# A change to a kernel

A Trainium2 kernel in raw Bass. Each change is traced through the code before it is run; then its result is given, and at the end why.

## The inputs

From the reference program:

~~~python
D_MODEL = 1024
BATCH = 1
SEQ = 512
DEPTH = 2
HEAD_DIM = 64
N_HEADS = D_MODEL // HEAD_DIM
D_FF = 4 * D_MODEL
DECAY_LORA = 64
AAA_LORA = 64
GATE_LORA = 160
N_SHIFT_MIX = 6
BLOCK_Q = 128
N_A_LAYERS = DEPTH // 2
N_B_LAYERS = DEPTH - N_A_LAYERS
NORM_EPS = 1e-6
GN_EPS = 64e-5
DEPTH_2 = 1
M_HEADS = 4
M_HEAD_DIM = 128
M_WIDTH = M_HEADS * M_HEAD_DIM
M_CHUNK = 128
CONV_WIDTH = 4
N_HEADS_2 = 8
N_KV_GROUPS = 2
N_REP = N_HEADS_2 // N_KV_GROUPS
N_HEAD_DIM = 64
N_WIDTH = N_HEADS_2 * N_HEAD_DIM
N_KV_WIDTH = N_KV_GROUPS * N_HEAD_DIM
CMP_BLOCK = 32
CMP_STRIDE = 16
CMP_HIDDEN = 2 * N_HEAD_DIM
SEL_BLOCK = 64
SEL_TOPK = 16
WINDOW = 512
NSA_Q_BLOCK = 64
REL_BUCKETS = 32
REL_MAX_DIST = 1024
N_BRANCH = 2
BRANCH_WIDTH = 512
D_FF_2 = -(-8 * D_MODEL // (3 * 256)) * 256
RMS_EPS = 1e-6
BIG = 1e9
IN_SIZES = (M_WIDTH, M_WIDTH, M_WIDTH, M_WIDTH, M_HEADS, M_HEADS,
            N_WIDTH, 6 * N_KV_WIDTH, 3 * N_HEADS_2, N_BRANCH * D_MODEL)
D_IN_TOTAL = sum(IN_SIZES)
def setup_inputs(seed=0):
    out = dict(first_inputs(seed))
    for name, value in second_inputs(seed + 1).items():
        if name != "x":
            out[name + "_2"] = value
    return out
def setup_inputs(seed=0):
    import zlib
    import numpy as np
    out = dict(_drawn_inputs(seed))
    spreads = {}
    factors = {'rwkv_w1': 8.0,
     'rwkv_w2': 8.0,
     'rwkv_a0': 4.129,
     'rwkv_a1': 4.284,
     'rwkv_a2': 4.305,
     'rwkv_k_k': 4.366,
     'rwkv_k_a': 3.219,
     'rwkv_lnx_w': 3.779,
     'rwkv_lnx_b': 8.0,
     'kv_norm_g': 4.382,
     'k_norm_g': 7.987,
     'attn_norm_g': 8.0,
     'q_norm_g': 8.0,
     'g_norm_mix_2': 7.857,
     'b_in_2': 3.533,
     'g_mlstm_head_2': 33.513,
     'pe_cmp_2': 5.161,
     'g_norm_ffn_2': 13.249,
     'g_final_2': 22.945}
    for name, (base, spread) in spreads.items():
        noise = np.random.default_rng([zlib.crc32(name.encode()), seed]).standard_normal(out[name].shape)
        drawn = base * np.exp(spread * noise) if base else spread * noise
        out[name] = __import__('jax').numpy.asarray(drawn.astype(out[name].dtype))
    for name, factor in factors.items():
        out[name] = (out[name] * factor).astype(out[name].dtype)
    return out
~~~

## The kernel

This version passes the check below. Parts that the changes do not touch are left out, as marked.

~~~python
import math
from contextlib import ExitStack
import numpy as np
import concourse.bass as bass
from concourse import mybir
from concourse.alu_op_type import AluOpType as ALU
ACT = mybir.ActivationFunctionType
F32 = mybir.dt.float32
F32R = mybir.dt.float32r
AX_X = mybir.AxisListType.X
P = 128
T = 512
D = 1024
KD = D // P
NT = T // P
# ... lines 16 to 23 left out
MQ, MK, MV, MO, MI, MF, NQ, NKV, NG, MERGE = 0, 512, 1024, 1536, 2048, 2052, 2056, 2568, 3336, 3360
N_CMP = (T - 32) // 16 + 1
REL_N = 1023
IDENT, ONES, HALFMEAN, FLIP, CAUSAL_NEG, LATE_POS, AFTER, FROM, LEVEL = 0, 1, 2, 3, 4, 5, 6, 7, 8
SLOTS = 4
# ... lines 29 to 71 left out
def build(nc, a, out, scratch):
    ctx = ExitStack()
    with ctx:
        def sb(name, shape):
            return ctx.enter_context(nc.sbuf_tensor(name, shape, F32))
        def sem(name):
            return ctx.enter_context(nc.semaphore(name))
        slabs_at = -(-nc.sbuf_base // 32) * 32
        SL = sb("slabs", [P, 9, KD, T])
        SR = nc.alloc_sbuf_tensor_at("slabs_rounded", [P, 9, KD, T], F32R, offset=slabs_at)
        slab = [SL[:, i] for i in range(9)]
        ring = sb("ring", [P, SLOTS, KD, 256])
        cmat = sb("cmat", [P, 22, P])
        PK = sb("PK", [P, 3 * P])
        T1, T2, T3, T4 = (sb(f"T{i}", [P, T]) for i in (1, 2, 3, 4))
        ar_at = -(-nc.sbuf_base // 32) * 32
        AR = sb("AR", [P, NT, 2, P])
        AR_rounded = nc.alloc_sbuf_tensor_at("AR_rounded", [P, NT * 2 * P], F32R, offset=ar_at)
        BK = sb("BK", [P, 2, T])
# ... lines 91 to 94 left out
        small = sb("small", [P, 64])
# ... lines 96 to 101 left out
        def par(name, i=0):
            r = rows[name][0] + i
            return PK[:, r:r + 1]
# ... lines 105 to 108 left out
        S0, S1, S2, S3, S4, S5, S6, S7, S8 = slab
        rstd = T4
        def flat(s):
            return s[:].rearrange("p k t -> p (k t)")
        stream = []
        pairs = {}
        ends = []
# ... lines 116 to 126 left out
        def add_pair(name, k_tiles, parts_of, halves=False):
            j = n_pairs[0]
            if name in pairs and pairs[name][0] + pairs[name][1] == j:
                pairs[name] = (pairs[name][0], pairs[name][1] + 1)
            else:
                pairs[name] = (j, 1)
            mine = []
            for k0 in range(0, k_tiles, KD):
                nk = min(KD, k_tiles - k0)
                mine.append((chunk(parts_of(k0, nk), nk), k0, nk))
                if halves:
                    split[mine[-1][0]] = len(split)
            pair_chunks.append(mine)
            ends.append(len(stream))
            n_pairs[0] += 1
        def cols(w, c0, n=256):
            return lambda k0, nk: [(0, w[k0 * P:(k0 + nk) * P, c0:c0 + n].rearrange("(k p) n -> p k n", p=P))]
        def gemm_plan(name, w, k_tiles, c0, n, halves=False):
            for i in range(n // 256):
                add_pair(name, k_tiles, cols(w, c0 + 256 * i), halves)
# ... lines 147 to 170 left out
        w_in = a["w_in_2"][0]
# ... lines 172 to 185 left out
        add_pair("ksw", KD, two(NKV + 256, NKV + 512))
        add_pair("vsw", KD, two(NKV + 384, NKV + 640))
        w_br = a["w_branch_2"][0]
        def branch_cols(n, c0):
            if n == 0:
                return lambda k0, nk: [(0, w_br[0][:, c0:c0 + 256].rearrange("(k p) n -> p k n", p=P))]
# ... lines 192 to 200 stand in the diff
            if kind == "in":
                for i in ffn_part[q]:
                    add_pair(f"gate_{i}", KD, cols(a["w_gate_2"][0], 256 * i), True)
                    add_pair(f"up_{i}", KD, cols(a["w_up_2"][0], 256 * i), True)
            else:
                gemm_plan(f"down{q}", a["w_down_2"][0][D * q:D * q + 256 * len(ffn_part[q]), :],
# ... lines 207 to 220 left out
        def split_range(name0, name1):
            first = split[pair_chunks[pairs[name0][0]][0][0]]
            last = split[pair_chunks[sum(pairs[name1]) - 1][-1][0]]
            return first, last
        s_const, s_x, s_par, s_lora, s_ffw, s_small_w, s_sel, s_cmp, s_bias = (
            sem(n) for n in ("const_loaded", "x_loaded", "params_loaded", "lora_loaded", "fgate_w_loaded",
                             "small_w_loaded", "sel_loaded", "cmp_w_loaded", "bias_rows_loaded"))
        s_oh, s_relst, s_hankel, s_wz = (sem(n) for n in ("onehot_loaded", "rel_stored", "hankel_loaded",
                                                          "small_w_zeroed"))
        slot_loaded = [sem(f"slot{i}_loaded") for i in range(SLOTS)]
        chunk_done = sem("chunk_multiplied")
        evacuated = [sem(f"pair_evacuated{i}") for i in range(2)]
        pe_t, pe_tc = sem("turned"), sem("turned_copied")
        norm_sq, norm_mm, norm_root, norm_out = (sem(n) for n in ("norm_squared", "norm_summed", "norm_rooted",
                                                                  "norm_written"))
        dchain, achain = sem("vector_chain"), sem("scalar_chain")
        mix_ready, lora1, lora1_out, lora2 = (sem(n) for n in ("mix_written", "lora1_done",
                                                                         "lora1_evacuated", "lora2_done"))
        lora2_out = sem("lora2_evacuated")
        setup_done = sem("setup_done")
        (p_kk, p_sq, p_c, p_exp, p_fm, p_x, p_xc, p_d, p_dc, p_t, p_tc, p_i, p_it, p_ic, p_ns,
         p_r, p_rc, p_sa, p_sac, p_st, p_stc, p_y, p_yc, p_cen2, p_out) = (
            sem("rwkv_" + n) for n in (
# ... lines 244 to 247 left out
        aux_filled = sem("aux_filled")
        aux_evac = [sem(f"aux_evacuated{i}") for i in range(2)]
        (h_sq, h_mm, h_rt, h_out) = (sem("headnorm_" + n) for n in ("squared", "summed", "rooted", "written"))
        (f_mm, f_rows, f_row2, f_cum) = (sem("fgate_" + n) for n in ("product", "rows", "row_parts", "summed"))
        (a_cb, a_cbc, a_s, a_l, a_e, a_p, a_t, a_tc, a_pv, a_o) = (
            sem("attn_" + n) for n in ("rowbias", "rowbias_copied", "scores", "logits", "exp", "probs", "turned",
                                       "turned_copied", "pv", "out_copied"))
        a_olo, f_w = sem("attn_out_split"), sem("fgate_w_split")
        (m_conv, m_silu, m_rows, m_rowx, m_rowd, m_gt, m_gtc) = (
            sem("mlstm_" + n) for n in ("conv", "silu", "rows", "row_parts", "row_done", "g_turned", "g_columns"))
        (m_b, m_bd, m_e, m_kt, m_pd, m_cn, m_cnd, m_num, m_hq, m_rms, m_rt, m_y) = (
            sem("mlstm_" + n) for n in ("bcast", "exponent", "exps", "kq", "probs", "state", "state_updated", "num",
                                        "h_squared", "rms", "rooted", "y"))
        (c_mm, c_hid, c_out, c_outc, z_row, z_rowc, z_flip, z_flipc) = (
            sem(n) for n in ("cmp_hidden", "cmp_silu", "cmp_out", "cmp_copied", "rel_row", "rel_row_copied",
                             "rel_flip", "rel_bias_ready"))
        w_hi, w_lo = sem("weights_hi"), sem("weights_lo")
        norm_h, norm_hi, hidden_lo = sem("norm_value"), sem("norm_hi"), sem("hidden_lo")
        q_zeroed = sem("query_halves_zeroed")
        m_kscaled = sem("mlstm_keys_scaled")
# ... lines 268 to 273 stand in the diff
        T5, T6 = rflat[:, 0:512], rflat[:, 512:1024]
        MT2, M0, M1, MTF, XX = (rflat[:, 1024 * i:1024 * (i + 1)].rearrange("p (u n) -> p u n", u=8)
                                for i in range(1, 6))
        NS = rflat[:, 6144:8192].rearrange("p (b u n) -> p b u n", b=2, u=8)
        KT = AR[:].rearrange("p c w t -> p (c w t)").rearrange("p (b t) -> p b t", b=2)
        lw1 = flat(S7)[:, 0:512].rearrange("p (k n) -> p k n", k=KD)
        la1 = flat(S7)[:, 512:1024].rearrange("p (k n) -> p k n", k=KD)
        lg1 = flat(S7)[:, 1024:2304].rearrange("p (k n) -> p k n", k=KD)
        lw2 = flat(S7)[0:64, 2304:3328]
# ... lines 283 to 288 stand in the diff
        HID_LO = [SR[:, 4], SR[:, 6]]
        w_hi_buf, w_lo_buf, w_hi_buf_o, w_lo_buf_o = (
            SR[:, i].rearrange("p k t -> p (k t)").rearrange("p (b k n) -> p b k n", b=2, k=KD) for i in (7, 8, 1, 2))
        def weights_split(ci):
            first, last = split_range("fox_o", "fox_o")
            hi, lo = (w_hi_buf_o, w_lo_buf_o) if first <= ci <= last else (w_hi_buf, w_lo_buf)
            return hi[:, ci % 2], lo[:, ci % 2]
        wff = RT[:].rearrange("p (k n) -> p k n", k=KD)
        WFF_HI, WFF_LO = (AR_rounded[:, 128 * i:128 * (i + 1)].rearrange("p (k n) -> p k n", k=KD) for i in range(2))
        KV_IN, Q_IN, FOX_OUT = [SR[:, 1], SR[:, 2]], [SR[:, 5], SR[:, 6]], [SR[:, 7], SR[:, 5]]
        fb = small[0:16, 24:25]
        sel = flat(S8)[0:16, 0:2048]
# ... lines 301 to 310 stand in the diff
        ones = mat(ONES)
        halfmean = mat(HALFMEAN)
        fox_units = []
        for e in range(KD):
            for hh in range(2):
                h = 2 * e + hh
                for tq in range(NT):
                    w = P * (tq + 1)
                    fox_units.append(dict(
                        q=QZ[hh][:, e, tq * P:tq * P + P], k=S3[:, e, 0:w], mask=True, w=w,
                        bias=CB[:, h % 2, 0:w], gate=None, clamp=False,
# ... lines 322 to 328 left out
        MVT = flat(S4)[:, 0:2048].rearrange("p (t n) -> p t n", t=NT)
# ... lines 330 to 332 left out
        KS = S5[:, 6, :]
        KW = S5[:, 7, :]
# ... lines 335 to 340 stand in the diff
        GC = sb("GC", [P, NT, 4])
        DC = sb("DC", [P, NT])
        PEH = sb("PEH", [P, 2])
        late = cmat[:, LEVEL:LEVEL + 14, :].rearrange("p a b -> p (a b)")
        RSI, REM, SELM, BVS = late[0:4, 0:512], late[0:4, 512:1024], late[0:4, 1024:1536], late[:, 1536:1792]
        GR, RI, RG, RMU = S6[0:24, 0, :], S6[0:4, 1, :], S6[0:4, 2, :], S6[0:4, 3, :]
# ... lines 347 to 361 left out
        for r in range(4):
            for g in range(2):
                h = 4 * g + r
                for tq in range(NT):
                    for b, br in enumerate(("cmp", "sel", "win")):
# ... lines 367 to 369 left out
                        if br == "cmp":
                            y0 = 415 - P * tq
                            bias = Z[h][:, y0:y0 + 16 * (N_CMP - 1) + 1:16]
                            v = [VC[0:N_CMP, g, :]]
                        else:
                            bias = Z[h][:, 384 - P * tq:512]
                            off = (0 if br == "sel" else 128) + 64 * g
                            v = [VSW[:, s, off:off + 64] for s in range(tq + 1)]
                        nsa_units.append(dict(
# ... lines 379 to 382 left out
                            ends_e=(g == 1 and tq == NT - 1 and b == 2)))
        NF, NN = len(fox_units), len(nsa_units)
        aux_n = {}
        for it in range(KD + 2):
            for name in ("ssq", "bon", "b0", "b1", "b2", "b3", "mean", "k0", "k1", "k2", "k3", "var",
                         "t0", "t1", "t2"):
                e = it - 2 if name in ("mean", "var") else it
                if 0 <= e < KD:
# ... lines 391 to 398 stand in the diff
                eng.wait_ge(evacuated[j % 2], j // 2 + 1)
        chunk_of = {ci: g for g, ci in split.items()}
# ... lines 401 to 414 left out
        def _(sp):
            for g, dmas in enumerate(loads):
                if g >= SLOTS and g - SLOTS in split:
                    sp.wait_ge(w_lo, split[g - SLOTS] + 1)
                elif g >= SLOTS:
                    sp.wait_ge(chunk_done, g - SLOTS + 1)
                if g == pair_chunks[pairs["rwkv_o"][0]][0][0]:
                    sp.wait_ge(p_out, KD)
                for dst, src in dmas:
                    sp.dma_start(dst, src).then_inc(slot_loaded[g % SLOTS], 16)
# ... lines 425 to 430 left out
        def _(pool):
            def load(dst, src, s):
                pool.dma_start(dst, src).then_inc(s, 16)
            def split_lo(name0, name1):
                split_lo_chunks(*split_range(name0, name1))
            def split_lo_chunks(first, last):
                for ci in range(first, last + 1):
                    g = chunk_of[ci]
                    nk = stream[g][2]
                    hi, lo = weights_split(ci)
                    pool.wait_ge(w_hi, ci + 1)
                    nc.gpsimd.tensor_tensor(lo[:, 0:nk], ring[:, g % SLOTS, 0:nk], hi[:, 0:nk].bitcast(F32),
                                            ALU.subtract).then_inc(w_lo, 1)
# ... lines 444 to 508 left out
            nc.gpsimd.memset(S2[64:128, :, :], 0.0).then_inc(q_zeroed, 1)
# ... lines 510 to 513 left out
            for e in range(0, KD, 2):
                pool.wait_ge(h_out, KD + e + 2)
                nc.gpsimd.memset(S1[0:64, e:e + 2, :], 0.0).then_inc(q_zeroed, 1)
# ... lines 517 to 543 left out
            hank = bass.AP(scratch.tensor, 0, [[1, P], [1024, 8], [1, 512]])
            load(HK, hank, s_hankel)
            pair_wait(pool, "kvc")
# ... lines 547 to 552 stand in the diff
            def gemm(name, rhs, tm=False, pair=None):
                first, n = pairs[name]
                for j in range(first, first + n) if pair is None else (first + pair,):
                    if j >= 2:
                        pe.wait_ge(evacuated[j % 2], j // 2)
                    b = 2 * (j % 2)
                    last_k = pair_chunks[j][-1][1] + pair_chunks[j][-1][2] - 1
                    for g, k0, nk in pair_chunks[j]:
                        pe.wait_ge(slot_loaded[g % SLOTS], landed[g])
                        w = ring[:, g % SLOTS]
                        if tm:
                            for t in range(NT):
                                for k in range(nk):
                                    mm = pe.matmul(bank[b + t // 2][:, 256 * (t % 2):256 * (t % 2) + 256],
                                                   rhs(k)[:, t * P:(t + 1) * P], w[:, k, :],
                                                   start=(k == 0), stop=(k == nk - 1))
                        else:
                            for half in range(2):
                                for k in range(nk):
                                    mm = pe.matmul(bank[b + half][:], w[:, k, half * P:(half + 1) * P], rhs(k0 + k),
                                                   start=(k0 + k == 0), stop=(k0 + k == last_k))
                        mm.then_inc(chunk_done, 1)
            def gemm_split(name, rhs, ready=None, tm=False, pair=None):
                first, n = pairs[name]
                for j in range(first, first + n) if pair is None else (first + pair,):
                    if j >= 2:
                        pe.wait_ge(evacuated[j % 2], j // 2)
                    b = 2 * (j % 2)
                    (g, k0, nk), = pair_chunks[j]
                    w_hi_of, w_lo_of = weights_split(split[g])
                    pe.wait_ge(w_lo, split[g] + 1)
                    if tm:
                        for t in range(NT):
                            o = bank[b + t // 2][:, 256 * (t % 2):256 * (t % 2) + 256]
                            for k in range(nk):
                                hi, lo = (x[:, t * P:(t + 1) * P] for x in rhs(k))
                                pe.matmul(o, hi, w_hi_of[:, k], start=(k == 0), stop=False)
                                pe.matmul(o, hi, w_lo_of[:, k], start=False, stop=False)
                                mm = pe.matmul(o, lo, w_hi_of[:, k], start=False, stop=(k == nk - 1))
                        mm.then_inc(chunk_done, 1)
                        continue
                    for half in range(2):
                        h = slice(half * P, (half + 1) * P)
                        for k in range(nk):
                            if ready is not None and j == first and half == 0:
                                ready(k)
                            hi, lo = rhs(k)
                            pe.matmul(bank[b + half][:], w_hi_of[:, k, h], hi, start=(k == 0), stop=False)
                            pe.matmul(bank[b + half][:], w_hi_of[:, k, h], lo, start=False, stop=False)
                            mm = pe.matmul(bank[b + half][:], w_lo_of[:, k, h], hi, start=False, stop=(k == nk - 1))
                    mm.then_inc(chunk_done, 1)
# ... lines 604 to 627 left out
            for i in range(3):
# ... lines 629 to 638 left out
                for e in range(KD):
# ... lines 640 to 646 left out
                        mm = pe.matmul(o, lg2b[:, e * P:(e + 1) * P], LH[0:32, 1, :], start=False, stop=True)
                    mm.then_inc(lora2, 1)
# ... lines 649 to 655 stand in the diff
                    pe.wait_ge(aux_evac[n % 2], n // 2)
                return bank[4 + n % 2]
# ... lines 658 to 802 left out
            def head_norm(n):
# ... lines 804 to 806 left out
                pe.matmul(bank[4 + n % 2][:], halfmean, (T1, T2)[n % 2][:], start=True, stop=True).then_inc(h_mm, 1)
# ... lines 808 to 810 left out
            gemm_split("fk", kv_in, lambda k: pe.wait_ge(norm_out, OUT_BEFORE["kv"] - 2 * KD + k + 1))
# ... lines 812 to 816 left out
            for k in range(KD):
                hi, lo = kv_in(k)
# ... lines 819 to 823 left out
            for i in range(5):
                if i < 4:
                    gemm_split("fq", q_in, pair=i)
                if i >= 1:
                    head_norm(KD + 2 * i - 2)
                    head_norm(KD + 2 * i - 1)
# ... lines 830 to 836 stand in the diff
                            pe.wait_ge(s_sel, 16)
                            pe.matmul(bank[2][:], sel[:, 0:P], NC, start=True, stop=True).then_inc(a_cb, 1)
# ... lines 839 to 843 left out
                        if i >= NS:
                            pe.wait_ge(a_l, base + i - NS + 1)
                        s = bank[s_banks[i % NS]]
                        mm = pe.matmul(s[:, 0:u["w"]], u["q"], u["k"], start=True, stop=not u["mask"])
# ... lines 848 to 868 stand in the diff
                            pe.wait_ge(o_sem, o_base + u["e"] - 1)
                        K = N_CMP if u["w"] == N_CMP else P
# ... lines 871 to 873 left out
                        mm.then_inc(a_pv, 1)
# ... lines 875 to 877 left out
            gemm_split("fox_o", lambda k: tuple(x[:, k] for x in FOX_OUT), lambda k: pe.wait_ge(a_olo, k + 1))
# ... lines 879 to 881 left out
            u1 = lambda k: S1[:, k, :]
# ... lines 883 to 889 left out
            mm.then_inc(z_flip, 1)
            pe.transpose(bank[5][:, 0:32], PEC, ident[0:32, 0:32]).then_inc(c_mm, 1)
# ... lines 892 to 926 left out
            for h in range(4):
# ... lines 928 to 963 left out
                pe.matmul(bank[4][:], ones, T2[:], start=True, stop=True).then_inc(m_rms, 1)
# ... lines 965 to 971 left out
            pe.wait_ge(m_y, 4)
            for h in range(8):
                if h >= 2:
                    pe.wait_ge(z_flipc, h - 1)
                pe.matmul(bank[6 + h % 2][:], mat(FLIP), HK[:, h, :], start=True, stop=True).then_inc(z_flip, 1)
            pe.wait_ge(z_flipc, 8)
# ... lines 978 to 989 stand in the diff
                    for i in ffn_part[q]:
                        gemm_split(f"gate_{i}", h_of, normed("ffn") if i == 0 else None)
                        gemm_split(f"up_{i}", h_of)
                else:
                    pair_wait(pe, f"up_{ffn_part[q][-1]}")
                    gemm_split(f"down{q}", hidden_of(q))
# ... lines 996 to 1007 left out
        def _(act):
            count = [0]
            A = nc.scalar.activation
            def link(ins):
                count[0] += 1
                ins.then_inc(achain, 1)
                act.wait_ge(achain, count[0])
            def evac(name, op, pair=None):
                first, n = pairs[name]
                for i in range(n) if pair is None else (pair,):
                    j = first + i
                    act.wait_ge(chunk_done, ends[j])
# ... lines 1020 to 1133 left out
            def split_hi(upto, last):
                while at[0] <= min(upto, last):
                    ci = at[0]
                    g = chunk_of[ci]
                    nk = stream[g][2]
                    act.wait_ge(slot_loaded[g % SLOTS], landed[g])
                    if ci >= 2:
                        act.wait_ge(chunk_done, chunk_of[ci - 2] + 1)
                    A(weights_split(ci)[0][:, 0:nk], ring[:, g % SLOTS, 0:nk], ACT.Copy).then_inc(w_hi, 1)
                    at[0] += 1
# ... lines 1144 to 1186 left out
            for i in range(4):
# ... lines 1188 to 1191 left out
                act.wait_ge(chunk_done, ends[j])
# ... lines 1193 to 1203 left out
            A(FPLUS, FPLUS, ACT.Ln, bias=one1[0:16]).then_inc(f_rows, 1)
# ... lines 1205 to 1213 left out
                    head_root(KD + 2 * i - 2)
                    head_root(KD + 2 * i - 1)
# ... lines 1216 to 1237 stand in the diff
                            act.wait_ge(a_pv, base + n - 2)
# ... lines 1239 to 1249 stand in the diff
            attention(fox_units, 0, Pb, PTb, 0)
            for i in range(4):
                act.wait_ge(chunk_done, chunk_of[first_o + i] + 1)
                split_hi(first_o + i + 2, last_o)
# ... lines 1254 to 1259 left out
            A(GR[0:24, :], bank[4][64:88, :], ACT.Copy).then_inc(m_rowx, 1)
# ... lines 1261 to 1264 left out
            A(GR[0:24, :], GR[0:24, :], ACT.Sigmoid, bias=small[0:24, 36:37]).then_inc(m_rowx, 1)
            act.wait_ge(z_flip, 1)
            for i in range(2):
                A(ROW[:, i * 512:(i + 1) * 512], bank[6 + i][0:8, :], ACT.Copy).then_inc(z_rowc, 1)
            act.wait_ge(c_mm, 1)
            A(PET, bank[5][:, 0:32], ACT.Copy).then_inc(c_hid, 1)
# ... lines 1271 to 1275 left out
            A(REM, REM, ACT.Exp, scale=-1.0).then_inc(m_rowx, 1)
            act.wait_ge(m_gt, 1)
            A(GC[:].rearrange("p c h -> p (c h)"), bank[4][:, 0:16], ACT.Copy)
            A(GT2[:].rearrange("p c h -> p (c h)"), bank[4][:, 32:128], ACT.Copy).then_inc(m_gtc, 1)
            for k in (4, 5, 6, 7, 0, 1, 2, 3):
                act.wait_ge(m_conv, k + 1)
                A(S3[:, k, :], S3[:, k, :], ACT.Silu).then_inc(m_silu, 1)
            def between(n):
                if n < 2:
                    evac("mo", lambda e, b: A(OG[:, e, :], b, ACT.Sigmoid, bias=par("b_mo", e)), n)
                elif n == 7:
                    act.wait_ge(c_mm, 3)
                    for j in range(2):
                        A(HID[:, j].rearrange("p g c -> p (g c)"), bank[2][:, 64 * j:64 * j + 2 * N_CMP], ACT.Silu,
                          bias=PEH[:, j:j + 1]).then_inc(c_hid, 1)
            for h in range(4):
# ... lines 1292 to 1297 left out
                A(T3[:], bank[4][:], ACT.Copy).then_inc(m_emc, 1)
                between(2 * h)
                act.wait_ge(m_hq1, h + 1)
                A(T2[:], T1[:], ACT.Square).then_inc(m_hq, 1)
                between(2 * h + 1)
                act.wait_ge(m_rms, h + 1)
                A(T2[:], bank[4][:], ACT.Sqrt, bias=eps6, scale=1.0 / P).then_inc(m_rt, 1)
# ... lines 1305 to 1311 stand in the diff
                    pair_wait(act, prev)
                act.wait_ge(chunk_done, ends[first])
                for half in range(2):
                    b = bank[2 * (first % 2) + half][:]
                    if bias is None:
                        ins = A(bufs[half][:], b, func)
                    else:
                        ins = A(bufs[half][:], b, func, bias=bias[half])
# ... lines 1320 to 1328 stand in the diff
            norm_halves("ffn")
            for kind, q in mlp_order(FFN_PARTS):
                if kind == "in":
                    for i in ffn_part[q]:
                        split_hi(split[pair_chunks[pairs[f"gate_{i}"][0]][0][0]] + 1, last)
                        sigs(f"gate_{i}", ACT.Silu, (T1, T2), None, f"up_{i - 1}" if i else None)
# ... lines 1335 to 1340 left out
            for n in range(2 * NT):
                act.wait_ge(fin_t, n + 1)
                A(S2[:, n, :], bank[6 + n % 2][:], ACT.Copy).then_inc(fin_c, 1)
        @block.vector
        def _(dve):
            V = nc.vector
            count = [0]
            def link(ins):
                count[0] += 1
                ins.then_inc(dchain, 1)
                dve.wait_ge(dchain, count[0])
            def evac(name, op, pair=None):
                first, n = pairs[name]
                for i in range(n) if pair is None else (pair,):
                    j = first + i
                    dve.wait_ge(chunk_done, ends[j])
# ... lines 1357 to 1369 left out
            def norm_split(name, outs):
# ... lines 1371 to 1373 left out
                N = KD * len(outs)
                for k in range(N + 1):
# ... lines 1376 to 1381 left out
                    if k:
                        hi, lo, _ = outs[(k - 1) // KD]
                        at = (k - 1) % KD
                        dve.wait_ge(norm_hi, SPLIT_BEFORE[name] + k)
                        V.tensor_tensor(lo[:, at], (T1, T2, T3)[(k - 1) % 3][:], hi[:, at].bitcast(F32),
                                        ALU.subtract).then_inc(norm_out, 1)
            def rounded(dst_hi, dst_lo, q):
                link(V.tensor_copy(dst_hi, q))
                return V.tensor_tensor(dst_lo, q, dst_hi.bitcast(F32), ALU.subtract)
# ... lines 1391 to 1416 left out
            V.tensor_scalar(omka, PK[:, r0:r0 + 8], -1.0, 1.0, ALU.mult, ALU.add)
            norm("rwkv", [(S1, lambda k: par("rwkv_norm_g", k))])
            dve.wait_ge(norm_out, KD)
            V.tensor_scalar(S2[:, :, 0:1], S1[:, :, 0:1], -1.0, None, ALU.mult)
            link(V.tensor_tensor(S2[:, :, 1:T], S1[:, :, 0:T - 1], S1[:, :, 1:T], ALU.subtract))
            for n, m in enumerate((1, 4, 5, 0, 2, 3)):
# ... lines 1423 to 1432 stand in the diff
            V.memset(SS[:], 0.0)
            def bc(ap, n):
# ... lines 1435 to 1445 left out
            def gap(g, S, F):
# ... lines 1447 to 1462 left out
                if F is not None:
                    if g == 0:
                        if F:
                            dve.wait_ge(p_fm, F)
                        V.tensor_scalar(T1[:], S8[:, F, :], par("rwkv_k_k", F), None, ALU.mult).then_inc(p_kk, 1)
# ... lines 1468 to 1521 left out
            for it in range(KD + 2):
                L, S, F = tiles_at(it)
                for lv in range(6):
                    gap(3 * lv, S, F)
                    for hh in range(2):
# ... lines 1527 to 1531 left out
                        if lv < 5:
                            V.tensor_tensor(M0[:, u4], c4(bank[2 + hh][:]), M0[:, u4], ALU.add).then_inc(p_dc, 1)
                        else:
                            if hh == 0 and S is not None:
                                dve.wait_ge(p_y, NT * (S + 1))
                            V.tensor_tensor(MTF[:, u4], c4(bank[2 + hh][:]), M1[:, u4], ALU.add).then_inc(p_dc, 1)
# ... lines 1538 to 1545 left out
            V.tensor_tensor(WFF_LO, wff, WFF_HI.bitcast(F32), ALU.subtract).then_inc(f_w, 1)
            for n in range(2 * KD):
                if n == KD:
# ... lines 1549 to 1552 left out
                    V.tensor_tensor_scan(NC, FONES, FPLUS, 0.0, ALU.mult, ALU.add).then_inc(f_cum, 1)
# ... lines 1554 to 1560 left out
                else:
                    for hh in range(2):
                        s = slice(64 * hh, 64 * hh + 64)
                        ins = V.scalar_tensor_tensor(out=QZ[hh][s, e, :], in0=S1[s, e, :],
                                                     scalar=par("q_norm_g", e)[s], in1=r[s],
                                                     op0=ALU.mult, op1=ALU.mult)
                ins.then_inc(h_out, 1)
# ... lines 1568 to 1583 stand in the diff
                    if 1 <= i <= N:
# ... lines 1585 to 1592 stand in the diff
                        if u["gate"] is None:
# ... lines 1594 to 1601 stand in the diff
            attention(fox_units, 0, Pb, PTb, (3, 4, 5))
            residual("fox_o")
# ... lines 1604 to 1606 left out
            norm("mix", [(S1, lambda k: par("g_norm_mix_2", k))])
            dve.wait_ge(s_small_w, 16 * 10)
            def evac_tm(name, dst, bias):
                first, n = pairs[name]
                for i in range(n):
                    j = first + i
                    dve.wait_ge(chunk_done, ends[j])
# ... lines 1614 to 1620 left out
            V.tensor_scalar(RMU, RMU, small[0:4, 34:35], small[0:4, 35:36], ALU.add, ALU.add).then_inc(m_rowx2, 1)
# ... lines 1622 to 1672 left out
            for h in range(4):
                dve.wait_ge(m_b, h + 1)
                V.tensor_tensor(c4(T1[:]), c4(bank[4][:]), mat(LATE_POS).unsqueeze(1).broadcast_to([P, 4, P]),
                                ALU.add).then_inc(m_bd, 1)
# ... lines 1677 to 1701 left out
                V.tensor_tensor(T1[:], bank[6][:], T3[:], ALU.mult).then_inc(m_hq1, 1)
# ... lines 1703 to 1705 left out
                link(V.tensor_tensor(T1[:], T1[:], T2[:], ALU.mult))
                V.scalar_tensor_tensor(out=YM[:, h, :], in0=T1[:], scalar=par("g_mlstm_head_2", h), in1=OG[:, h, :],
                                       op0=ALU.mult, op1=ALU.mult).then_inc(m_y, 1)
            for h in range(8):
                dve.wait_ge(z_flip, h + 2)
                V.memset(Z[h][:, 512:896], NEG)
# ... lines 1712 to 1731 stand in the diff
            for kind, q in mlp_order(FFN_PARTS):
                if kind == "out":
                    residual(f"down{q}")
                    continue
                for i in ffn_part[q]:
                    pair_wait(dve, f"gate_{i}")
                    j = pairs[f"up_{i}"][0]
                    dve.wait_ge(chunk_done, ends[j])
# ... lines 1740 to 1768 left out
~~~

## The check

Each version is built for the chip and then run in the instruction-level simulator with its race detector on. The run must end, and the outputs must be finite and agree with the reference within bounds. A version can fail by a data race, a semaphore race, a deadlock, NaN or inf, wrong values, a read of memory that it has not written, or a refusal by the build. The simulator fills memory that was never written with NaN and refuses most reads of bytes that still belong to an earlier tile. The race detector takes semaphore waits and drains, with what follows from them, as order. Queue order serves between TensorE's matmuls and transposes, except in the row-tile case below; on another engine it does not order a compute instruction's write after an earlier compute instruction's read, whatever the distance. It also counts as data races, when nothing orders them, two engines on one PSUM bank and 32-partition quadrant, reads included; two matmuls from different row tiles of one tiling mode into one bank and quadrant; and two Pool instructions in which different Q7 cores both read or both write the same 16 partitions, the cores being counted from each operand's start partition. A wait on an engine's compute instruction covers its earlier compute instructions. Most reads of SBUF or PSUM bytes last written under another tensor's name are refused, padding included.

## Change 1, to the kernel above

~~~diff
--- before.py
+++ after.py
@@ -192,9 +192,9 @@
             return lambda k0, nk: [(0, w_br[1][:, c0:c0 + 256])]
         for i in range(4):
             for n in range(2):
-                add_pair(f"merge{n}_{i}", KD, cols(w_in, MERGE + D * n + 256 * i))
-                add_pair(f"branch{n}_{i}", 4, branch_cols(n, 256 * i))
-        gemm_plan("w_out", a["w_out_2"][0], KD, 0, D)
+                add_pair(f"merge{n}_{i}", KD, cols(w_in, MERGE + D * n + 256 * i), True)
+                add_pair(f"branch{n}_{i}", 4, branch_cols(n, 256 * i), True)
+        gemm_plan("w_out", a["w_out_2"][0], KD, 0, D, True)
         FFN_PARTS = -(-FF2 // 1024)
         ffn_part = [range(4 * q, min(4 * q + 4, FF2 // 256)) for q in range(FFN_PARTS)]
         for kind, q in mlp_order(FFN_PARTS):
@@ -268,6 +268,7 @@
         m_rowx2, m_hq1, m_em, m_emc = (sem(n) for n in ("mlstm_f_row", "mlstm_h", "mlstm_bound",
                                                         "mlstm_bound_copied"))
         s_dup = sem("cmp_inputs_doubled")
+        u_hi, u_lo, y_hi, y_lo = (sem(n) for n in ("mix_input_hi", "mix_input_lo", "mixers_out_hi", "mixers_out_lo"))
         y_done, fin_t, fin_c, s_out = (sem(n) for n in ("nsa_done", "final_turned", "final_copied", "stored"))
         PROD = SL[:, 2:4].rearrange("p s k t -> p (s k t)").rearrange("p (b w u n) -> p b w u n", b=2, w=4, u=8)
         rflat = ring[:].rearrange("p s k n -> p (s k n)")
@@ -283,6 +284,8 @@
         la2 = flat(S8)[0:64, 0:1024]
         lg2 = flat(S8)[:, 1024:2048]
         lg2b = flat(S8)[0:32, 2048:3072]
+        KMIX = [T1[:], T2[:], T3[:], T4[:], BK[:, 0], BK[:, 1]] + [
+            AR[:].rearrange("p c w t -> p (c w t)")[:, T * i:T * (i + 1)] for i in range(2)]
         LH = AR[:].rearrange("p c w t -> p (c w t)").rearrange("p (w t) -> p w t", w=2)
         HHI, HLO = SR[:, 1], SR[:, 2]
         HID_HI = [SR[:, 3], SR[:, 5]]
@@ -301,10 +304,10 @@
         NC, FLOGIT = BK[0:16, 0], BK[0:16, 1]
         FPLUS, FONES = (AR[:].rearrange("p c w t -> p (c w t)")[0:16, T * i:T * (i + 1)] for i in range(2))
         CB = flat(S8)[:, 2560:3584].rearrange("p (b t) -> p b t", b=2)
-        Pb = flat(S6)[:, 0:2048].rearrange("p (b t) -> p b t", b=4)
-        PTb = flat(S6)[:, 2048:3584].rearrange("p (b t) -> p b t", b=3)
-        mx = small[:, 26:30]
-        rs = small[:, 56:60]
+        Pb = flat(S6)[:, 0:2560].rearrange("p (b t) -> p b t", b=5)
+        PTb = flat(S6)[:, 2560:4096].rearrange("p (b t) -> p b t", b=3)
+        mx = small[:, 26:31]
+        rs = small[:, 56:61]
         QZ = [S2, S1]
         FV = flat(S4).rearrange("p (t n) -> p t n", t=NT)
         ident = mat(IDENT)
@@ -335,6 +338,7 @@
         Z = [(S7 if h < 4 else S8)[:].rearrange("p k t -> p (k t)")[:, 1024 * (h % 4):1024 * (h % 4) + 896]
              for h in range(8)]
         VSW = BK[:].rearrange("p b t -> p (b t)").rearrange("p (t n) -> p t n", t=NT)
+        U, Y, MIXED = [SR[:, 4], SR[:, 2]], [SR[:, 3], SR[:, 6]], [SR[:, 5], SR[:, 1]]
         GT2 = sb("GT2", [P, NT, 24])
         KC = sb("KC", [P, 32])
         VC = sb("VC", [P, 2, 64])
@@ -391,8 +395,10 @@
                     aux_n[name, e] = len(aux_n)
         def tiles_at(it):
             return tuple(e if 0 <= e < KD else None for e in (it - 1, it - 2, it))
-        Pn = flat(S3)[:, 0:2048].rearrange("p (b t) -> p b t", b=4)
-        PTn = flat(S3)[:, 2048:3584].rearrange("p (b t) -> p b t", b=3)
+        Pn = flat(S3)[:, 0:2560].rearrange("p (b t) -> p b t", b=5)
+        PTn = flat(S3)[:, 2560:4096].rearrange("p (b t) -> p b t", b=3)
+        def merge_gates(n, i):
+            return (T3, T4) if n else (T1, T2) if i % 2 == 0 else (BK[:, 0], BK[:, 1])
         def pair_wait(eng, name):
             first, n = pairs[name]
             for j in range(max(first, first + n - 2), first + n):
@@ -547,6 +553,20 @@
             for odd in range(2):
                 for g in range(2):
                     load(DUP[64 * odd:64 * odd + 64, :, g, 0:T - odd], KVC[64 * g:64 * g + 64, :, odd:T], s_dup)
+            pool.wait_ge(u_hi, 1)
+            pool.wait_ge(z_flip, 9)
+            for half in range(2):
+                k = slice(4 * half, 4 * half + 4)
+                nc.gpsimd.tensor_tensor(U[1][:, k], SR[:, 1, k].bitcast(F32), U[0][:, k].bitcast(F32), ALU.subtract
+                                        ).then_inc(u_lo, 1)
+            first, _ = split_range("merge0_0", "merge0_0")
+            for n in range(8):
+                if n:
+                    pool.wait_ge(w_lo, first + 2 * n + 1)
+                    split_lo_chunks(first + 2 * n + 1, first + 2 * n + 1)
+                else:
+                    split_lo_chunks(first, first + 1)
+            split_lo("w_out", "w_out")
             split_lo("gate_0", "down2")
         @block.tensor
         def _(pe):
@@ -649,7 +669,7 @@
                     q += 1
             for i, name in enumerate("rkv"):
                 pe.wait_ge(mix_ready, 4 + i)
-                gemm(name, lambda k: S3[:, k, :])
+                gemm(name, (lambda k: KMIX[k]) if name == "k" else (lambda k: S3[:, k, :]))
             def aux(name, e):
                 n = aux_n[name, e]
                 if n >= 2:
@@ -830,7 +850,7 @@
             pe.wait_ge(f_cum, 1)
             def attention(units, base, Pt, PTt, o_sem, o_base, s_banks):
                 N, NS = len(units), len(s_banks)
-                for i in range(N + 3):
+                for i in range(N + 4):
                     if i < N:
                         u = units[i]
                         if u["rowbias"] is not None and i == 0:
@@ -848,21 +868,21 @@
                         if u["mask"]:
                             mm = pe.matmul(s[:, u["w"] - P:u["w"]], ident, mat(CAUSAL_NEG), start=False, stop=True)
                         mm.then_inc(a_s, 1)
-                    if 2 <= i < N + 2:
-                        n = i - 2
+                    if 3 <= i < N + 3:
+                        n = i - 3
                         u = units[n]
                         pe.wait_ge(a_p, base + n + 1)
                         if n >= 2:
                             pe.wait_ge(a_tc, base + n - 1)
                         b = bank[6 + n % 2]
                         if u["w"] == N_CMP:
-                            mm = pe.transpose(b[0:N_CMP, 0:P], Pt[:, n % 4, 0:N_CMP], ident)
+                            mm = pe.transpose(b[0:N_CMP, 0:P], Pt[:, n % 5, 0:N_CMP], ident)
                         else:
                             for s in range(len(u["v"])):
-                                mm = pe.transpose(b[:, s * P:(s + 1) * P], Pt[:, n % 4, s * P:(s + 1) * P], ident)
+                                mm = pe.transpose(b[:, s * P:(s + 1) * P], Pt[:, n % 5, s * P:(s + 1) * P], ident)
                         mm.then_inc(a_t, 1)
-                    if i >= 3:
-                        n = i - 3
+                    if i >= 4:
+                        n = i - 4
                         u = units[n]
                         pe.wait_ge(a_tc, base + n + 1)
                         if u["first"] and u["e"] >= 2:
@@ -978,12 +998,14 @@
             pe.wait_ge(c_outc, 1)
             attention(nsa_units, NF, Pn, PTn, a_o, KD, (2, 3, 4, 5))
             pe.wait_ge(a_o, KD + 4)
+            pe.wait_ge(u_lo, 2)
             for i in range(4):
                 for n in range(2):
-                    gemm(f"merge{n}_{i}", u1)
-                    gemm(f"branch{n}_{i}", lambda k, n=n: S6[:, 4 * n + k, :])
+                    gemm_split(f"merge{n}_{i}", lambda k: (U[0][:, k], U[1][:, k]))
+                    pe.wait_ge(y_lo, n + 1)
+                    gemm_split(f"branch{n}_{i}", lambda k, n=n: (Y[0][:, 4 * n + k], Y[1][:, 4 * n + k]))
             pair_wait(pe, "branch1_3")
-            gemm("w_out", lambda k: S2[:, k, :])
+            gemm_split("w_out", lambda k: (MIXED[0][:, k], MIXED[1][:, k]))
             norm("ffn")
             for kind, q in mlp_order(FFN_PARTS):
                 if kind == "in":
@@ -1216,22 +1238,22 @@
             def attention(units, base, Pt, PTt, o_base):
                 N = len(units)
                 fox = units[0]["mask"]
-                for i in range(N + 4):
+                for i in range(N + 5):
                     if i < N:
                         u = units[i]
                         if u["rowbias"] is not None and i == 0:
                             act.wait_ge(a_cb, 1)
                             A(CB[:, 0, :], bank[2][:], ACT.Copy).then_inc(a_cbc, 1)
                         act.wait_ge(a_l, base + i + 1)
-                        p = Pt[:, i % 4, 0:u["w"]]
-                        A(p, p, ACT.Exp, bias=mx[:, i % 4:i % 4 + 1], accum_out=rs[:, i % 4:i % 4 + 1]
+                        p = Pt[:, i % 5, 0:u["w"]]
+                        A(p, p, ACT.Exp, bias=mx[:, i % 5:i % 5 + 1], accum_out=rs[:, i % 5:i % 5 + 1]
                           ).then_inc(a_e, 1)
                         if u["next_rowbias"] is not None:
                             h = u["next_rowbias"]
                             act.wait_ge(a_cb, h + 1)
                             A(CB[:, h % 2, :], bank[2][:], ACT.Copy).then_inc(a_cbc, 1)
-                    if 2 <= i < N + 2:
-                        n = i - 2
+                    if 3 <= i < N + 3:
+                        n = i - 3
                         u = units[n]
                         act.wait_ge(a_t, base + n + 1)
                         if n >= 3:
@@ -1239,11 +1261,13 @@
                         K = N_CMP if u["w"] == N_CMP else P
                         w = P if u["w"] == N_CMP else u["w"]
                         A(PTt[0:K, n % 3, 0:w], bank[6 + n % 2][0:K, 0:w], ACT.Copy).then_inc(a_tc, 1)
-                    if 4 <= i and units[i - 4]["ends_e"]:
-                        e = units[i - 4]["e"]
-                        act.wait_ge(a_pv, base + i - 3)
+                    if 5 <= i and units[i - 5]["ends_e"]:
+                        e = units[i - 5]["e"]
+                        act.wait_ge(a_pv, base + i - 4)
                         dst = FOX_OUT[0][:, e] if fox else YN[:, e, :]
                         A(dst, bank[e % 2][:], ACT.Copy).then_inc(a_o, 1)
+                    if not fox and i == N // 2 + 2:
+                        split_hi(split_range("merge0_0", "merge0_0")[0], last_m)
                     if fox and i in (N, N + 1):
                         split_hi(split_range("fox_o", "fox_o")[0] + i - N, last_o)
             first_o, last_o = split_range("fox_o", "fox_o")
@@ -1305,7 +1329,15 @@
             act.wait_ge(c_out, 1)
             A(KC[:, 0:N_CMP], bank[5][:, 0:N_CMP], ACT.Copy)
             A(VC[0:N_CMP].rearrange("p g d -> p (g d)"), bank[5][0:N_CMP, 128:256], ACT.Copy).then_inc(c_outc, 1)
+            first_m, last_m = split_range("merge0_0", "w_out")
+            assert first_m % 2 == 0
+            act.wait_ge(m_y, 4)
+            A(U[0], SR[:, 1].bitcast(F32), ACT.Copy).then_inc(u_hi, 1)
             attention(nsa_units, NF, Pn, PTn, KD)
+            split_hi(first_m + 1, last_m)
+            act.wait_ge(a_o, KD + 4)
+            for n in range(2):
+                A(Y[0][:, 4 * n:4 * n + 4], Y[1][:, 4 * n:4 * n + 4].bitcast(F32), ACT.Copy).then_inc(y_hi, 1)
             def sigs(name, func, bufs, bias, prev):
                 first, n = pairs[name]
                 if prev is not None:
@@ -1320,9 +1352,14 @@
                 ins.then_inc(evacuated[first % 2], 1)
             for i in range(4):
                 for n in range(2):
-                    prev = f"branch{n}_{i - 1}" if i else None
-                    sigs(f"merge{n}_{i}", ACT.Sigmoid, (T1, T2) if n == 0 else (T3, T4),
+                    last_use = i - 1 if n else i - 2
+                    prev = f"branch1_{last_use}" if last_use >= 0 else None
+                    ci = first_m + 4 * i + 2 * n
+                    split_hi(ci + 1, last_m)
+                    split_hi(ci + 2, last_m)
+                    sigs(f"merge{n}_{i}", ACT.Sigmoid, merge_gates(n, i),
                          [par("b_merge", 8 * n + 2 * i + half) for half in range(2)], prev)
+            split_hi(last_m, last_m)
             norm("ffn")
             first, last = split_range("gate_0", f"down{FFN_PARTS - 1}")
             split_hi(first + 1, last)
@@ -1423,10 +1460,12 @@
                 if n >= 1:
                     if n <= 3:
                         dve.wait_ge(lora1, (1, 2, 4)[n - 1])
+                    elif n == 4:
+                        dve.wait_ge(lora2, 3 * KD)
                     else:
-                        dve.wait_ge(chunk_done, ends[sum(pairs["rk"[n - 4]]) - 1])
+                        dve.wait_ge(chunk_done, ends[sum(pairs["r"]) - 1])
                 for k in range(KD):
-                    ins = V.scalar_tensor_tensor(out=S3[:, k, :], in0=S2[:, k, :], scalar=par("rwkv_mu", 8 * m + k),
+                    ins = V.scalar_tensor_tensor(out=KMIX[k] if n == 4 else S3[:, k, :], in0=S2[:, k, :], scalar=par("rwkv_mu", 8 * m + k),
                                                  in1=S1[:, k, :], op0=ALU.mult, op1=ALU.add)
                 ins.then_inc(mix_ready, 1)
             pair_wait(dve, "v")
@@ -1568,16 +1607,16 @@
             def attention(units, base, Pt, PTt, s_banks):
                 N, NS = len(units), len(s_banks)
                 fox = units[0]["mask"]
-                for i in range(N + 6):
+                for i in range(N + 7):
                     if i < N:
                         u = units[i]
                         if u["rowbias"] is not None:
                             dve.wait_ge(a_cbc, u["rowbias"] + 1)
                         dve.wait_ge(a_s, base + i + 1)
-                        if i >= 4:
-                            dve.wait_ge(a_t, base + i - 3)
-                        p = Pt[:, i % 4, 0:u["w"]]
-                        m = mx[:, i % 4:i % 4 + 1]
+                        if i >= 5:
+                            dve.wait_ge(a_t, base + i - 4)
+                        p = Pt[:, i % 5, 0:u["w"]]
+                        m = mx[:, i % 5:i % 5 + 1]
                         link(V.tensor_tensor_reduce(p, bank[s_banks[i % NS]][:, 0:u["w"]], u["bias"], 1.0, -3e38,
                                                     ALU.add, ALU.max, m))
                         V.tensor_scalar(m, m, -1e20, -1.0, ALU.max, ALU.mult).then_inc(a_l, 1)
@@ -1585,8 +1624,8 @@
                         n = i - 1
                         u = units[n]
                         dve.wait_ge(a_e, base + n + 1)
-                        r = rs[:, n % 4:n % 4 + 1]
-                        p = Pt[:, n % 4, 0:u["w"]]
+                        r = rs[:, n % 5:n % 5 + 1]
+                        p = Pt[:, n % 5, 0:u["w"]]
                         if u["clamp"]:
                             link(V.tensor_scalar(r, r, 1e-30, None, ALU.max))
                         link(V.reciprocal(r, r))
@@ -1594,8 +1633,8 @@
                             V.tensor_scalar(p, p, r, None, ALU.mult).then_inc(a_p, 1)
                         else:
                             V.tensor_scalar(p, p, r, u["gate"], ALU.mult, ALU.mult).then_inc(a_p, 1)
-                    if fox and 6 <= i and units[i - 6]["ends_e"]:
-                        e = units[i - 6]["e"]
+                    if fox and 7 <= i and units[i - 7]["ends_e"]:
+                        e = units[i - 7]["e"]
                         dve.wait_ge(a_o, e + 1)
                         V.tensor_tensor(FOX_OUT[1][:, e], bank[e % 2][:], FOX_OUT[0][:, e].bitcast(F32),
                                         ALU.subtract).then_inc(a_olo, 1)
@@ -1712,20 +1751,31 @@
                 V.tensor_copy(Z[h][:, 0:512], bank[6 + h % 2][:]).then_inc(z_flipc, 1)
             dve.wait_ge(m_gtc, 1)
             attention(nsa_units, NF, Pn, PTn, (2, 3, 4, 5))
+            for n in range(2):
+                dve.wait_ge(y_hi, n + 1)
+                V.tensor_tensor(Y[1][:, 4 * n:4 * n + 4], Y[1][:, 4 * n:4 * n + 4].bitcast(F32),
+                                Y[0][:, 4 * n:4 * n + 4].bitcast(F32), ALU.subtract).then_inc(y_lo, 1)
             for i in range(4):
                 for n in range(2):
-                    bufs = (T1, T2) if n == 0 else (T3, T4)
+                    if 2 * i + n < 7:
+                        ci = split_range("merge0_0", "merge0_0")[0] + 4 * i + 2 * n + 2
+                        hi, lo = weights_split(ci)
+                        dve.wait_ge(w_hi, ci + 1)
+                        dve.wait_ge(w_lo, ci)
+                        V.tensor_tensor(lo, ring[:, chunk_of[ci] % SLOTS], hi.bitcast(F32), ALU.subtract
+                                        ).then_inc(w_lo, 1)
+                    gates, first_gates = merge_gates(n, i), merge_gates(0, i)
                     pair_wait(dve, f"merge{n}_{i}")
                     j = pairs[f"branch{n}_{i}"][0]
                     dve.wait_ge(chunk_done, ends[j])
                     for half in range(2):
                         b = bank[2 * (j % 2) + half][:]
-                        if n == 0:
-                            ins = V.tensor_tensor(S2[:, 2 * i + half, :], b, bufs[half][:], ALU.mult)
-                        else:
-                            link(V.tensor_tensor(bufs[half][:], b, bufs[half][:], ALU.mult))
-                            ins = V.tensor_tensor(S2[:, 2 * i + half, :], S2[:, 2 * i + half, :], bufs[half][:],
-                                                  ALU.add)
+                        q = gates[half][:]
+                        ins = V.tensor_tensor(q, b, q, ALU.mult)
+                        if n == 1:
+                            link(ins)
+                            link(V.tensor_tensor(q, q, first_gates[half][:], ALU.add))
+                            ins = rounded(MIXED[0][:, 2 * i + half], MIXED[1][:, 2 * i + half], q)
                     ins.then_inc(evacuated[j % 2], 1)
             residual("w_out")
             norm_split("ffn", [(HHI, HLO, lambda k: par("g_norm_ffn_2", k))])
~~~

### Trace

1. Hunks in order.
   - merge, branch and w_out chunks become split chunks.
   - New semaphores u_hi, u_lo, y_hi, y_lo.
   - KMIX lies over T1 to T4, BK and AR.
   - Pb, mx and rs go from 4 to 5 deep.
   - U = SR4/SR2, Y = SR3/SR6, MIXED = SR5/SR1.
   - Pn goes to 5 deep, and merge_gates is added.
   - Pool makes U low and the odd low weights.
   - PE multiplies k from KMIX. Its attention skew grows by one, and merge, branch and w_out use gemm_split.
   - Act gets the same skew, an early split_hi, U high, Y high, and split_hi calls in the merge loop.
   - DVE waits on lora2 for n == 4 and gets the 5-deep attention, Y low, even low weights and rounded MIXED.

2. KMIX. Eight tiles of 512: four T, two BK, and AR (4*2*128 = 1024) gives two. At n = 4 DVE waits `lora2, 3 * KD` = 24. LH lies in AR and is read by the lora2 matmuls, so they are finished. n = 5 rewrites S3 after `chunk_done` for r, the last reader of S3. Any use of T1 to T4 or BK by the lora evacuation is left out.

3. Five-deep buffers. 5*512 + 3*512 = 4096, exactly one slab. Unit 5 reuses buffer 0: DVE waits `a_t, base + 1`, so unit 0's transpose is done. For unit 50 it waits base+46, which is unit 45 in the same buffer. rs[0] is rewritten by exp 5 after a_l of unit 5, issued behind DVE's scale of unit 0. Owners of `small` columns 30 and 60 are left out.

4. Does the new skew cycle? PE trip 3 issues score 3 and transpose 0. Act trip 3 does exp 3 and copy 0. PE trip 4 multiplies unit 0 after `a_tc, base + 1`. DVE unit 5 needs transpose 0, which PE issued on trip 3. Last trip: PE i = N+3 multiplies unit N-1. Act i = N+4 waits `a_pv, base + N`, which is reached. DVE takes the fox low part at i-7, within N+7. No cycle.

5. Early split_hi against Z. N = 8*4*3 = 96, so it runs at i = 50. Units 0 to 47 have r = 0 and 1, thus h = 0, 4, 1, 5. Even first_m writes S7[0:2048] = Z[0], Z[1]; the Pool's low part writes S8[0:2048] = Z[4], Z[5]. Act has waited a_l for unit 50, so DVE's reads of all four are complete. The Pool gets there through w_hi. The second half is written after the whole attention. The order holds.

6. w_lo now has two incrementers. Let F be first_m. Pool makes F and F+1. DVE at m = 0 waits w_lo >= F+2, makes F+2, giving F+3. Pool at n = 1 waits F+3 and makes F+3. Middle, m = 3: DVE waits F+8 and makes F+8; Pool n = 4 waits F+9. Last: DVE m = 6 makes F+14, Pool n = 7 waits F+15 and makes F+15, then Pool alone makes the four w_out chunks. Each hand-over between Pool and DVE follows a wait for all increments before it, and Pool's own increments come in order, so no wait can be met by a different set.

7. Does the merge loop deadlock? Act at m = 0 makes F+2 after merge 0 is multiplied, then evacuates merge 0. At m = 1 it makes F+3 after branch 0 is multiplied. PE's branch 0 needs w_lo for F+1, which Pool makes from the split before the loop. PE's merge 1 needs F+2 from DVE and the evacuation of merge 0 from Act; neither needs merge 1. At m = 7 Act makes F+16 after merge 7, and later F+17 after branch 7. SP waits for the low split four chunks back. This closes without a cycle.

8. Gate buffers. merge0_2 reuses T1/T2; it waits branch1_0, whose DVE step last read them through first_gates. merge1_1 waits branch1_0 for T3/T4. merge0_1 uses BK: VSW's last reads were attention matmuls, before the final a_o that Act waited for.

9. MIXED and Y lifetimes. S3 receives Y high only after `a_o, KD + 4`, past every Pn/PTn use. S5 and S1 receive MIXED after the attention and after `u_lo, 2`, the last read of u. The S4 and S2 claims depend partly on left-out placements (HK, others). `z_flip, 9` orders the Pool's write after the eight FLIP matmuls, in case HK is in S2.

10. Under which name are the inputs of the splits written? Two tensors share the slab bytes: `SL = sb("slabs", ...)` and `SR = nc.alloc_sbuf_tensor_at("slabs_rounded", ..., offset=slabs_at)`. The mixer input is written by `norm("mix", [(S1, ...)])`, and S1 is `SL[:, 1]`, so those bytes belong to "slabs". The added line is `A(U[0], SR[:, 1].bitcast(F32), ACT.Copy)`: a read through "slabs_rounded". bitcast changes the dtype, not the tensor. Does any printed line rewrite slab 1 through SR between the two? KV_IN, the fox_o weights and HHI in the two mlps used SR1 earlier, before this norm; HHI for ffn and MIXED low come later. None lies between. The check refuses most reads of bytes last written under another tensor's name.

11. Do the other printed bitcast reads do the same? `hi[:, 0:nk].bitcast(F32)`, `WFF_HI.bitcast(F32)`, `FOX_OUT[0][:, e].bitcast(F32)` and rounded's `dst_hi.bitcast(F32)` all read bytes just written through that rounded tensor. Thus they give no case of crossing names. The new Pool line with `SR[:, 1, k].bitcast(F32)` repeats the crossing. Y does also: the removed branch gemm read `S6[:, 4 * n + k, :]`, the slabs name, while `Y[1]` is `SR[:, 6]`.

12. Weighing. Waits, counts and the numeric split (high/low products, including lo·hi and hi·lo) hold where visible, and no race or cycle was found. The one fault standing is the read through slabs_rounded of bytes that were written through slabs. It is met on every schedule, first at Act's U copy before the NSA attention. What is uncertain is whether a left-out line of norm writes through the other name; its printed argument S1 says otherwise. The forecast is a refused read of another tensor's bytes.

Verdict before the run: it reads memory that it has not written, or goes out of bounds (chance of passing: 36 in 100).

### Result

The version read memory that it had not written, or went out of bounds.

~~~text
RuntimeError: Attempt to read data for sbuf tensor slabs_rounded_49 (id: 7) accessed memory that's potentially conflicting with
  - slabs (line 76, 
~~~

## Trying a fix

Step 10 found this: slabs_rounded_49 is the name that the U copy reads slab 1 through, while norm wrote it through slabs; step 11 adds the Pool and Y reads. The message is cut before the instruction. A repair must read S1 and S6 by their writer's name, keeping rounded outputs.

~~~diff
--- before.py
+++ after.py
@@ -558,5 +558,5 @@
             for half in range(2):
                 k = slice(4 * half, 4 * half + 4)
-                nc.gpsimd.tensor_tensor(U[1][:, k], SR[:, 1, k].bitcast(F32), U[0][:, k].bitcast(F32), ALU.subtract
+                nc.gpsimd.tensor_tensor(U[1][:, k], S1[:, k, :], U[0][:, k].bitcast(F32), ALU.subtract
                                         ).then_inc(u_lo, 1)
             first, _ = split_range("merge0_0", "merge0_0")
@@ -1333,10 +1333,10 @@
             assert first_m % 2 == 0
             act.wait_ge(m_y, 4)
-            A(U[0], SR[:, 1].bitcast(F32), ACT.Copy).then_inc(u_hi, 1)
+            A(U[0], S1[:, :, :], ACT.Copy).then_inc(u_hi, 1)
             attention(nsa_units, NF, Pn, PTn, KD)
             split_hi(first_m + 1, last_m)
             act.wait_ge(a_o, KD + 4)
             for n in range(2):
-                A(Y[0][:, 4 * n:4 * n + 4], Y[1][:, 4 * n:4 * n + 4].bitcast(F32), ACT.Copy).then_inc(y_hi, 1)
+                A(Y[0][:, 4 * n:4 * n + 4], S6[:, 4 * n:4 * n + 4, :], ACT.Copy).then_inc(y_hi, 1)
             def sigs(name, func, bufs, bias, prev):
                 first, n = pairs[name]
@@ -1754,5 +1754,5 @@
             for n in range(2):
                 dve.wait_ge(y_hi, n + 1)
-                V.tensor_tensor(Y[1][:, 4 * n:4 * n + 4], Y[1][:, 4 * n:4 * n + 4].bitcast(F32),
+                V.tensor_tensor(Y[1][:, 4 * n:4 * n + 4], S6[:, 4 * n:4 * n + 4, :],
                                 Y[0][:, 4 * n:4 * n + 4].bitcast(F32), ALU.subtract).then_inc(y_lo, 1)
             for i in range(4):
~~~

All four source reads now use slabs, the name of norm's output and of the S6 reads in the removed branch gemm. Shapes, bytes and waits stay equal. The Y low step reads slabs and writes the same elements through slabs_rounded, which should be accepted. A race or an overwritten left-out tensor in slab 4 or 2, hidden by the early stop, is the main remaining risk; a pass is more likely. Chance of passing: 73 in 100.

The patched version was refused by the build.

~~~text
DOES NOT COMPILE: (TensorTensor: I-792)Source Kernel "kernel:"File "kernel.py",line 560 [INTERNAL_ERROR] [NCC_IBIR228] State buffer allocation failed: total size of tensors that need to be allocated in state buffer to execute I-792 exceeds state buffer per-partition capacity.
Total accessed bytes per partition: 294920
Tensor details:
slabs: 147456 Bytes per Partition and total of: 18874368 Bytes in SB
slabs_rounded_49: 147456 Bytes per Partition and total of: 18874368 Bytes in SB
slabs_rounded_49: 147456 Bytes per Partition and total of: 18874368 Bytes in SB
SB partition size: 229376
[cut]
~~~

### A second try, on top of the first

The first cause is not refuted, but its patch fell short: it put both names into one instruction, so this run never reached the simulator. I-792, a TensorTensor at line 560, likely the Pool's U low step, accesses slabs and slabs_rounded. The build adds each tensor's whole size, 147456 + 147456 = 294912 bytes per partition, and reports 294920 against 229376, although the two lie on the same bytes. The U copy, the Y copy and the Y low step would carry the same pair. Existing splits avoid it: norm_split subtracts from T1 to T3. A repair can copy S1 and S6 into plain tiles first, then round and subtract from those. T1 to T4, the first four of KMIX, likely have no user between m_y 4 and the merge gates. Eight k tiles through four need two rounds, the second after the low step has read the first.

~~~diff
--- before.py
+++ after.py
@@ -554,10 +554,11 @@
                 for g in range(2):
                     load(DUP[64 * odd:64 * odd + 64, :, g, 0:T - odd], KVC[64 * g:64 * g + 64, :, odd:T], s_dup)
-            pool.wait_ge(u_hi, 1)
             pool.wait_ge(z_flip, 9)
             for half in range(2):
-                k = slice(4 * half, 4 * half + 4)
-                nc.gpsimd.tensor_tensor(U[1][:, k], S1[:, k, :], U[0][:, k].bitcast(F32), ALU.subtract
-                                        ).then_inc(u_lo, 1)
+                pool.wait_ge(u_hi, half + 1)
+                for k in range(4):
+                    ins = nc.gpsimd.tensor_tensor(U[1][:, 4 * half + k], KMIX[k],
+                                                  U[0][:, 4 * half + k].bitcast(F32), ALU.subtract)
+                ins.then_inc(u_lo, 1)
             first, _ = split_range("merge0_0", "merge0_0")
             for n in range(8):
@@ -1333,10 +1334,18 @@
             assert first_m % 2 == 0
             act.wait_ge(m_y, 4)
-            A(U[0], S1[:, :, :], ACT.Copy).then_inc(u_hi, 1)
+            def round_staged(src, dst, n, hi_sem, lo_sem):
+                for k in range(4):
+                    link(A(KMIX[k], src[:, 4 * n + k, :], ACT.Copy))
+                for k in range(4):
+                    ins = A(dst[:, 4 * n + k], KMIX[k], ACT.Copy)
+                ins.then_inc(hi_sem, 1)
+                act.wait_ge(lo_sem, n + 1)
+            for n in range(2):
+                round_staged(S1, U[0], n, u_hi, u_lo)
             attention(nsa_units, NF, Pn, PTn, KD)
             split_hi(first_m + 1, last_m)
             act.wait_ge(a_o, KD + 4)
             for n in range(2):
-                A(Y[0][:, 4 * n:4 * n + 4], S6[:, 4 * n:4 * n + 4, :], ACT.Copy).then_inc(y_hi, 1)
+                round_staged(S6, Y[0], n, y_hi, y_lo)
             def sigs(name, func, bufs, bias, prev):
                 first, n = pairs[name]
@@ -1754,6 +1763,8 @@
             for n in range(2):
                 dve.wait_ge(y_hi, n + 1)
-                V.tensor_tensor(Y[1][:, 4 * n:4 * n + 4], S6[:, 4 * n:4 * n + 4, :],
-                                Y[0][:, 4 * n:4 * n + 4].bitcast(F32), ALU.subtract).then_inc(y_lo, 1)
+                for k in range(4):
+                    ins = V.tensor_tensor(Y[1][:, 4 * n + k], KMIX[k], Y[0][:, 4 * n + k].bitcast(F32),
+                                          ALU.subtract)
+                ins.then_inc(y_lo, 1)
             for i in range(4):
                 for n in range(2):
~~~

Each instruction now names at most one of the two slab tensors, and each read uses its writer's name. Act's link orders copy before rounding; its wait on u_lo or y_lo protects the tiles before reuse and before merge0_0's gates. The Pool needs z_flip 9, which PE and DVE reach without Act's next work, so no cycle shows. A left-out user of T4, or an unseen owner of slab 2 or 4, could still fail it; a pass is somewhat more likely. Chance of passing: 69 in 100.

The patched version passed the check.

The run confirms that the staged copies clear both the name refusal and the build's refusal; it was not run on a chip. Every new instruction names at most one of the two slab tensors. The patch quiets the checks rather than mending a fault that a chip would meet: the same values are rounded and subtracted, by way of `T1` to `T4`. The first try's expectation that the Y low step, which reads slabs and writes slabs_rounded, should be accepted was wrong: by the build's sum that step exceeds the partition just as the U low step at line 560 did. What is given up is an overlap: Act waits for both U low rounds before the NSA attention, where the second wait could stand before the Y copies. That T1 to T4 were free rested on left-out lines. No round was tested alone.

## Why change 1 failed

One rule decides why change 1 failed, and a second decides why the first patch was refused. By the check's text, most reads of bytes under another name than that of the tensor that last wrote them are refused; `bitcast` changes only the dtype. The older reads, such as `FOX_OUT[0][:, e].bitcast(F32)`, were safe because their bytes had just been written under the rounded name.

By the build's message, one instruction may not access tensors whose whole sizes add up to more than a partition of state buffer, even where they share addresses. Slab-to-slab work within one name is counted once, and `norm_split` kept to that by subtracting from `T1` to `T3`. Reading `S1` and `S6` directly met the first rule and broke the second. Staging through `KMIX[0:4]` meets both.

Only the checker objects: by the code's offsets and dtypes, both names give identical fp32 bits at one address, after the same waits. No run was made on a chip.

The trace in hindsight. The forecast was right, and steps 10 and 11 decided it. Recounts hold: 96 NSA units with the early split at 50, the `w_lo` sequence up to F+15 followed by four w_out chunks, and 5*512 + 3*512 = 4096. Step 12's doubt about a hidden rounded write in `norm` was not tested alone, but the patched version reads `S1` under the slabs name and passes, so none stands there. Steps 2, 3 and 9 rested partly on left-out lines (lora evacuation, owners of `small` columns, placement of `HK`). The patched version keeps those edits and passes, which clears them for the simulator only. The trace did not look at the build's size total, which came up only once the names were mended.

To carry over. When a change adds reads through one of several tensors that share the same bytes, such as a rounded alias of a slab, find the last write of those bytes and the tensor name it used. `bitcast` on the alias does not restore the writer's name. When mending the name, also add up the whole tensors that one instruction then touches; if together they exceed the partition, staging through a small tile is one way out.
